# Two-layer attention and retention trunk with convolutional feed-forward and final normalisation

A Trainium2 kernel in Tile, and a series of changes to it. Each change is traced through the code, then its result is given.

The kernel runs two layers of a mixer (attention and retention heads) and a gated feed-forward over 544 columns held as two halves of 272, and ends with a normalisation. Every large product is a block of `main`. Its float32 weights arrive by DMA from the sync queue, are split into a high and a low part in `wh` and `wl`, and are multiplied in three passes into one of two "main" PSUM tiles. Side work (norms, evacuations, attention, retention) is written as generators that `Stream` interleaves with the blocks, choosing pieces by the modelled times in `Clock`. Most SBUF temporaries share the tag "blk" with 51 slots, side products use four "sec" banks, and constants sit in a pool with one slot per tag. Semaphores and slot waits come from the order in which the code emits its reads and writes.

## The inputs

The reference program's inputs, by name, type and shape:

~~~text
x_prompt: float32 [1, 512, 1024]
x_sample: float32 [8, 4, 1024]
cache_win_k: float32 [2, 8, 1024, 8, 64]
cache_win_v: float32 [2, 8, 1024, 8, 64]
state_ret: float32 [2, 8, 4, 128, 128]
state_conv: float32 [2, 8, 2, 5632]
norm1_w: float32 [2, 1024]
w_in: float32 [2, 1024, 3584]
ret_gn_w: float32 [2, 512]
w_out: float32 [2, 1024, 1024]
norm2_w: float32 [2, 1024]
w_up: float32 [2, 1024, 5632]
conv_w: float32 [2, 3, 5632]
conv_b: float32 [2, 5632]
w_down: float32 [2, 2816, 1024]
final_norm_w: float32 [1024]
~~~

## The kernel

This version passes the check below. Parts that the changes do not touch are left out, as marked.

~~~python
from contextlib import ExitStack
import numpy as np
import concourse.bass as bass
import concourse.tile as tile
from concourse import mybir
from concourse._compat import with_exitstack
F32 = mybir.dt.float32
F32R = mybir.dt.float32r
AF = mybir.ActivationFunctionType
OP = mybir.AluOpType
PSUM = bass.MemoryType.PSUM
DEPTH, D, SEQ, NB, T = 2, 1024, 512, 8, 4
PAST = 1024
NT = SEQ + NB * T
HC = NT // 2
PC = SEQ // 2
SC = NB * T // 2
KB = D // 128
ZB = 28
FB = 22
GROUPS = ((0, 5), (5, 10), (10, 14), (14, 18), (18, 22))
EPS = 1e-6
NEG = -1e30
BLK = 562
NBLK = 51
DECAY = [float(np.exp(np.float32(128.0) * np.log1p(-np.exp2(np.float32(-5.0 - h))))) for h in range(4)]
DECAY_S = [float(np.exp(np.float32(4.0) * np.log1p(-np.exp2(np.float32(-5.0 - h))))) for h in range(4)]
CONST = {}
# ... lines 29 to 33 left out
NCONST = _at
P_NORM, P_GN = 0, 40
NPAR = 48
NCONV = 352
EARLY = 640
SEM = {"pe": 0.22, "act": 0.2, "dve": 0.14, "pool": 0.08, "sp": 0.1}
def need(kind, *aps, banks=0):
    return kind, aps, banks
def free_size(ap):
    n = 1
    for d in ap.shape[1:]:
        n *= d
    return n
class Clock:
    def __init__(self):
        self.now = dict.fromkeys(SEM, 0.0)
        self.dma = 0.0
        self.wrote, self.used = {}, {}
    @staticmethod
    def key(ap):
        return ap.tensor.name
    def when(self, eng, aps):
        t = 0.0
        for ap in aps:
            e, end = self.wrote.get(self.key(ap), (eng, 0.0))
            t = max(t, end if e == eng else end + SEM[eng])
        return t
    def issue(self, eng, outs, ins, cost):
        t = max(self.now[eng], self.when(eng, ins))
        for o in outs:
            for e, end in (self.wrote.get(self.key(o), (eng, 0.0)), self.used.get(self.key(o), (eng, 0.0))):
                if e != eng:
                    t = max(t, end + SEM[eng])
        end = t + cost
        self.now[eng] = end
        for i in ins:
            self.used[self.key(i)] = (eng, end)
        for o in outs:
            self.wrote[self.key(o)] = (eng, end)
class Engine:
    def __init__(self, clock, kind, eng):
        self.clock, self.kind, self.eng = clock, kind, eng
    def __getattr__(self, method):
        f = getattr(self.eng, method)
        def call(*args, **kw):
            aps = [a for a in args if isinstance(a, bass.AP)]
            named = {k: a for k, a in kw.items() if isinstance(a, bass.AP)}
            outs, ins = aps[:1], aps[1:] + [a for k, a in named.items() if k != "accum_out"]
            if "accum_out" in named:
                outs.append(named["accum_out"])
            if method == "tensor_tensor_reduce":
                outs.append(ins.pop())
            self.charge(method, outs, ins, args, kw)
            return f(*args, **kw)
        return call
    def charge(self, method, outs, ins, args, kw):
        c, kind = self.clock, self.kind
        n = free_size(outs[0]) if outs else 0
        if method == "dma_start":
            c.now["sp"] = max(c.now["sp"], c.when("sp", ins)) + 0.06
            c.dma = max(c.dma, c.now["sp"] + 0.8) + n * outs[0].shape[0] * 4 / 3.6e5
            c.wrote[c.key(outs[0])] = ("sp", c.dma + 1.0)
            return
        if kind == "pe":
            rows = outs[0].shape[0]
            if method == "transpose":
                cost = max(n, 128) * 2 / 2400
            elif (kw["lhsT"]).dtype == F32R:
                cost = max(n / 2400, 0.107)
            else:
                cost = max(n * 4 / 2400, 0.21) / (1 if rows > 64 else 128 // rows)
            cost += 0.003
        elif kind == "act":
            ptr = sum(free_size(i) == 1 for i in ins[1:])
            cost = 1.3 if method.startswith("preload") else n / 1200 + 0.093 * (1 + ptr)
        elif kind == "dve":
            half = method in ("tensor_scalar", "tensor_copy")
            cost = (n * (0.5 if half else 1) + 66 + (60 if len(ins) > 2 else 0)) / 960
        else:
            cost = 0.1 + n * (2.2 if len(ins) > 1 else 1.0) / 1000
        c.issue(kind, outs, ins, cost)
PACE = 0.4
URGENT = ("evac", "norm", "tail", "ffn", "feed")
class Stream:
    def __init__(self, clock, share):
        self.clock = clock
        self.credit = 0.0
        self.share = share
        self.gens = []
        self.banks = 4
        self.block = 0
    def spawn(self, gen, name, first=None):
        g = [gen, name, first or need("if", lambda: True)]
        if name == "norm":
            self.gens.insert(0, g)
        else:
            self.gens.append(g)
    def _run(self, g):
        t = self.clock.now["pe"]
        try:
            g[2] = next(g[0])
        except StopIteration:
            self.gens.remove(g)
        self.credit -= self.clock.now["pe"] - t
    def _ready(self, g, now):
        kind, aps, banks = g[2]
        if kind == "if":
            return aps[0]()
        if banks > self.banks:
            return False
        if kind == "pe":
            return self.clock.when(kind, aps) <= now
        idle = g[1] in URGENT or self.clock.now[kind] <= now + 0.6
        return idle and self.clock.when(kind, aps) <= now + 0.25
    def one(self, gated):
        now = self.clock.now["pe"]
        piece = None
        for g in self.gens:
            if g[2][0] != "pe":
                if self._ready(g, now):
                    self._run(g)
                    return True
            elif piece is None and (not gated or self.credit > 0 or g[1] == "norm") and self._ready(g, now):
                piece = g
        if piece:
            self._run(piece)
        return piece is not None
    def pump(self, cost=0.0):
        self.credit = min(self.credit + self.share * cost, 4.0)
        while self.one(True):
            pass
    def before(self, aps):
        while self.clock.when("pe", aps) > self.clock.now["pe"] and self.one(False):
            pass
    def until(self, cond):
        while not cond():
            if not self.one(False):
                wait = [g for g in self.gens if g[2][0] != "if" and g[2][2] <= self.banks]
                self._run(min(wait, key=lambda g: self.clock.when(g[2][0], g[2][1])))
    def drain(self, name):
        self.until(lambda: not any(g[1].startswith(name) for g in self.gens))
@with_exitstack
def trunk(ctx: ExitStack, tc: tile.TileContext, xin, w_in, w_out, w_up, w_down, kc, vc, s0, sctx_d, params_d,
          consts_d, rope_d, y_o, kv_o, pret_o, sret_o, conv_o):
    nc = tc.nc
    clock = Clock()
    pe, act, dve, pool, sp = (Engine(clock, k, e) for k, e in (
        ("pe", nc.tensor), ("act", nc.scalar), ("dve", nc.vector), ("pool", nc.gpsimd), ("sp", nc.sync)))
    cpool = ctx.enter_context(tc.tile_pool(name="consts", bufs=1))
    wpool = ctx.enter_context(tc.tile_pool(name="weights", bufs=1))
    work = ctx.enter_context(tc.tile_pool(name="work", bufs=1))
    psum = ctx.enter_context(tc.tile_pool(name="psum", bufs=1, space=PSUM))
    ctx.enter_context(tc.manual_schedule())
    st = Stream(clock, 0.8)
    uid = [0]
    def name(s):
        uid[0] += 1
        return f"{s}_{uid[0]}"
    def blk(shape, dt=F32, s="b"):
        return work.tile(shape, dt, name=name(s), tag="blk", bufs=NBLK)
    def PE(*aps, banks=0):
        return need("pe", *aps, banks=banks)
    def EW(eng, *aps):
        return need(eng, *aps)
    def IF(f):
        return need("if", f)
    def store(dst, src):
        def gen():
            sp.dma_start(dst, src)
            return
            yield
        st.spawn(gen(), "store", EW("sp", src))
    rot = {}
    def rotate(t, tag, bufs):
        ends = rot.setdefault(tag, [])
        if len(ends) >= bufs:
            old = clock.key(ends[len(ends) - bufs])
            last = max(clock.used.get(old, ("pe", 0.0)), clock.wrote.get(old, ("pe", 0.0)), key=lambda v: v[1])
            clock.used[clock.key(t)] = last
        ends.append(t)
        return t
    def sec(shape):
        st.banks -= 1
        return psum.tile(shape, F32, name=name("sec"), tag="sec", bufs=4)
    def done(n=1):
        st.banks += n
    def small(shape, s, bufs):
        return work.tile(shape, F32, name=name(s), tag=s, bufs=bufs)
    main = []
    halves = []
    def add_block(src, nk, rhs, evac, pre=None):
        i = len(main)
        parts = [(0, nk)] if nk <= 4 else [(0, (nk + 1) // 2), ((nk + 1) // 2, nk)]
        main.append(dict(src=src, nk=nk, rhs=rhs, evac=evac, pre=pre, first=len(halves), parts=parts))
        for a, b in parts:
            halves.append((i, a, b))
    raw, split = {}, {}
    def load_w(s):
        if s < len(halves):
            i, a, b = halves[s]
            raw[s] = rotate(wpool.tile([128, b - a, 128], F32, name=name("raw"), tag="raw", bufs=6), "raw", 6)
            sp.dma_start(raw[s], main[i]["src"][:, a:b, :])
    def split_w(s):
        if s < len(halves):
            i, a, b = halves[s]
            if i >= len(main) - KB:
                hi, lo = (blk([128, b - a, 128], F32R, n) for n in ("wh", "wl"))
            else:
                hi, lo = (rotate(wpool.tile([128, b - a, 128], F32R, name=name(n), tag=n, bufs=5), n, 5)
                          for n in ("wh", "wl"))
            w = raw.pop(s)
            act.activation(hi, w, AF.Copy)
            dve.tensor_sub(lo, w, hi.bitcast(F32))
            split[s] = (hi, lo)
    x = [cpool.tile([128, 2, HC], F32, name=f"x{n}") for n in range(KB)]
    par = cpool.tile([128, NPAR], F32, name="par")
    taps = cpool.tile([128, NCONV], F32, name="taps")
    ones = cpool.tile([128, 128], F32, name="ones")
    eps = cpool.tile([128, 1], F32, name="eps")
    cst = [cpool.tile([128, n], F32, name=f"cst{n}") for n in (EARLY, NCONST - EARLY)]
    C = {n: cst[0][:, a:a + w] if a < EARLY else cst[1][:, a - EARLY:a - EARLY + w] for n, (a, w) in CONST.items()}
    ident = C["ident"]
    evacs = []
    def main_bank():
        st.until(lambda: len(evacs) < 2)
        return rotate(psum.tile([128, 2, 512], F32, name=name("ps"), tag="main", bufs=2), "main", 2)
    class Norm:
        def __init__(self, idx):
            self.idx = idx
            self.h, self.l = [], []
            self.acc = self.rstd = None
        def weight(self, n):
            return par[:, P_NORM + self.idx * 8 + n:P_NORM + self.idx * 8 + n + 1]
        def scale(self, n):
            w = self.weight(n)
            h = blk([128, 2, HC], F32R, "xh")
            l = blk([128, 2, HC], F32R, "xl")
            act.activation(h, x[n], AF.Copy, scale=w)
            dve.scalar_tensor_tensor(l, x[n], w, h.bitcast(F32), op0=OP.mult, op1=OP.subtract)
            self.h.append(h)
            self.l.append(l)
        def feed(self, n):
            if n == 0:
                act.preload_act_table_set("natural_log_exp_and_others")
            sq = blk([128, 2, HC], F32, "sq")
            if n == KB - 1:
                act.activation(sq, x[n], AF.Square)
                self.scale(n)
            else:
                self.scale(n)
                act.activation(sq, x[n], AF.Square)
            self.add(n, sq)
        def square(self, n):
            sq = blk([128, 2, HC], F32, "sq")
            if n < 4:
                pool.tensor_mul(sq, x[n], x[n])
            else:
                act.activation(sq, x[n], AF.Square)
            if n == 0:
                self.acc = sq
            else:
                (pool if n < 4 else dve).tensor_add(self.acc, self.acc, sq)
        def later(self, n):
            def gen():
                self.feed(n)
                return
                yield
            st.spawn(gen(), "feed", EW("act", x[n]))
        def ready(self, n=KB):
            st.until(lambda: len(self.h) >= n)
        def add(self, n, sq):
            if n == 0:
                self.acc = sq
            else:
                (dve if n == KB - 1 else pool).tensor_add(self.acc, self.acc, sq)
        def rsqrt(self, ps, shape):
            r, v, t = (blk(shape, F32, s) for s in ("rstd", "var", "tmp"))
            yield EW("act", *ps)
            for c, p in enumerate(ps):
                act.activation(r[:, c], p[:, :HC], AF.Ln, bias=eps, scale=1.0 / D)
            act.activation(r, r, AF.Exp, scale=-0.5)
            for c, p in enumerate(ps):
                dve.tensor_scalar(v[:, c], p[:, :HC], -0.5 / D, -0.5 * EPS, op0=OP.mult, op1=OP.add)
            done(len(ps))
            yield EW("dve", r)
            dve.tensor_mul(t, r, r)
            yield EW("dve", t)
            dve.tensor_mul(t, t, v)
            yield EW("dve", t)
            dve.scalar_tensor_tensor(r, t, 1.5, r, op0=OP.add, op1=OP.mult)
            return r
        def finish(self):
            yield IF(lambda: len(self.h) == KB)
            yield PE(self.acc, banks=2)
            ps = [sec([128, 512]) for c in range(2)]
            for c in range(2):
                pe.matmul(ps[c][:, :HC], lhsT=ones, rhs=self.acc[:, c, :], start=True, stop=True)
            self.acc = None
            self.rstd = yield from self.rsqrt(ps, [128, 2, HC])
    class Last(Norm):
        def part(self, n, c, ps):
            if n == 0:
                if c == 0:
                    act.preload_act_table_set("natural_log_exp_and_others")
                self.parts, self.out, self.sq = 0, [], {}
            if n % 2 == 0:
                self.out.append(blk([128, 2, HC], F32, "yo"))
            xc, o = x[n][:, c], self.out[-1]
            dve.tensor_add(xc, xc, ps)
            st.spawn(self.square(n, c, xc, o), "feed", EW("act", xc))
            if n == KB - 1:
                st.spawn(self.tail(c, self.out), "tail")
        def square(self, n, c, xc, o):
            sq = blk([128, HC], F32, "sq")
            act.activation(sq, xc, AF.Square)
            act.activation(o[:, n % 2], xc, AF.Copy, scale=self.weight(n))
            if n == 0:
                self.acc = sq
            elif n < KB - 2:
                (dve if c else pool).tensor_add(self.acc, self.acc, sq)
            else:
                self.sq[n] = sq
            self.parts += 1
            return
            yield
        def tail(self, c, out):
            yield IF(lambda: self.parts >= KB - 2)
            yield PE(self.acc, banks=1)
            p = sec([128, 512])
            pe.matmul(p[:, :HC], lhsT=ones, rhs=self.acc, start=True, stop=False)
            for n in (KB - 2, KB - 1):
                yield IF(lambda: n in self.sq)
                yield PE(self.sq[n])
                pe.matmul(p[:, :HC], lhsT=ones, rhs=self.sq[n], start=False, stop=n == KB - 1)
            r = yield from self.rsqrt([p], [128, 1, HC])
            for m in (0, 2, 1, 3):
                yield EW("dve", r)
                (pool if m == 1 or c == 0 else dve).tensor_mul(out[m], out[m], r.to_broadcast([128, 2, HC]))
                sp.dma_start(y_o[c, :, 2 * m:2 * m + 2], out[m])
    norms = [[Norm(0), Norm(2)], [Norm(1), Norm(3)], [Last(4)]]
    def rhs_of(norm):
        def get(k):
            norm.ready(k + 1)
            return norm.h[k], norm.l[k]
        return get
    def two(ap, w):
        return ap.rearrange("p (c n) -> p c n", c=2)
    def scaled_out(ps, rstd, dst):
        dve.tensor_mul(two(dst[:, 0:SEQ], PC), ps[:, :, 0:PC], rstd[:, :, 0:PC])
        dve.tensor_mul(two(dst[:, SEQ:NT], SC), ps[:, :, PC:HC], rstd[:, :, PC:HC])
    def rotary_out(ps, cos, sin, half, dst):
        a = blk([128, 2, HC], F32, "ra")
        b = blk([128, 2, HC], F32, "rb")
        dve.tensor_mul(a, ps[:, :, :HC], cos)
        for q in range(0, 128, 2 * half):
            lo, hi = slice(q, q + half), slice(q + half, q + 2 * half)
            dve.tensor_mul(b[lo], ps[hi, :, :HC], sin[hi])
            dve.tensor_mul(b[hi], ps[lo, :, :HC], sin[lo])
        pool.tensor_add(two(dst[:, 0:SEQ], PC), a[:, :, 0:PC], b[:, :, 0:PC])
        pool.tensor_add(two(dst[:, SEQ:NT], SC), a[:, :, PC:HC], b[:, :, PC:HC])
    def rsqrt_small(out, var, n):
        v = small([128, n], "rsv", 2)
        t = small([128, n], "rst", 2)
        act.activation(out, var, AF.Ln, bias=eps)
        act.activation(out, out, AF.Exp, scale=-0.5)
        dve.tensor_scalar(v, var, -0.5, -0.5 * EPS, op0=OP.mult, op1=OP.add)
        yield EW("dve", out)
        dve.tensor_mul(t, out, out)
        dve.tensor_mul(t, t, v)
        dve.scalar_tensor_tensor(out, t, 1.5, out, op0=OP.add, op1=OP.mult)
    def lazy(evac, norm, copy=False):
        def start(ps):
            def gen(ps):
                yield IF(lambda: norm.rstd is not None)
                yield EW("dve", ps, norm.rstd)
                evac(ps)
                if not copy:
                    evacs.pop(0)
            if copy:
                kept = blk([128, 2, HC], F32, "ev")
                act.activation(kept, ps[:, :, :HC], AF.Copy)
                ps = kept
            else:
                evacs.append(ps)
            st.spawn(gen(ps), "evac")
        return start
    class Layer:
        pass
    def rope_tables(L, l, first):
        def load():
            tabs = []
            for j in (first, first + 1):
                t = blk([128, 2, HC], F32, "rope")
                sp.dma_start(t, rope_d[:, j])
                tabs.append(t)
            L.tab[first] = tabs
        return load
    def fold_tables(L, first, norm):
        for t in L.tab[first]:
            pool.tensor_mul(t, t, norm.rstd)
    def att_pair(L, l, hp):
        q, k, v = L.qa[hp], L.ka[hp], L.va[hp]
        yield PE(v, banks=2)
        ps = sec([128, 4, 128])
        for c in range(4):
            pe.transpose(ps[:, c, :], v[:, c * 128:(c + 1) * 128], ident)
        ps2 = sec([32, 128])
        pe.transpose(ps2, v[:, SEQ:NT], ident)
        L.va[hp] = None
        yield EW("act", ps)
        vt = blk([128, 4, 128], F32, "vt")
        act.activation(vt, ps, AF.Copy)
        act.activation(L.vs[:, hp * 128:(hp + 1) * 128], ps2, AF.Copy)
        done(2)
        qs, ks = [], []
        kl = blk([128, SEQ], F32R, "kl")
        for s in range(2):
            r, o = slice(64 * s, 64 * s + 64), slice(64 - 64 * s, 128 - 64 * s)
            kk, qq = blk([128, SEQ], F32R, "kk"), blk([128, SEQ], F32R, "qq")
            yield EW("act", q, k)
            act.activation(qq[r], q[r, :SEQ], AF.Copy)
            act.activation(kk[r], k[r, :SEQ], AF.Copy)
            act.activation(kk[o], k[r, :SEQ], AF.Copy)
            yield EW("dve", qq, kk)
            dve.tensor_sub(qq[o], q[r, :SEQ], qq[r].bitcast(F32))
# ... lines 459 to 513 left out
    def pace(L):
        at = L.base + L.steps * PACE
        L.steps += 1
        return IF(lambda: st.block >= at)
# ... lines 518 to 600 left out
    def load_k(L, l, g, hp):
        L.kt[g, hp] = []
        for i in range(5):
            t = blk([128, 512], F32, "kt")
            sp.dma_start(t, kc[l, g, hp, i])
            L.kt[g, hp].append(t)
    def load_v(L, l, g, j):
        L.vt[g, j] = []
        for i in range(4):
            t = blk([128, 512], F32, "vt")
            sp.dma_start(t, vc[l, g, j, i])
            L.vt[g, j].append(t)
    def split_cat(L, k):
        h = blk([128, 2, HC], F32R, "ch")
        lo = blk([128, 2, HC], F32R, "cl")
        act.activation(h, L.cat[k], AF.Copy)
        dve.tensor_sub(lo, L.cat[k], h.bitcast(F32))
        L.cath[k] = (h, lo)
        L.cat[k] = None
# ... lines 620 to 707 left out
    def ret_gate(L, l, h, on):
        yield PE(on, banks=1)
        ps = sec([128, 4, 128])
        for c in range(4):
            pe.transpose(ps[:, c, :], on[:, c, :], ident)
        yield EW("dve", ps, L.sg[h])
        gw = par[:, P_GN + l * 4 + h:P_GN + l * 4 + h + 1]
        dve.scalar_tensor_tensor(L.cat[h][:, :, 0:PC], ps.rearrange("p (c a) n -> p c (a n)", c=2), gw,
                                 L.sg[h][:, :, 0:PC], op0=OP.mult, op1=OP.mult)
        done()
        L.have.add(("gate", h))
# ... lines 719 to 750 left out
    def ret_state(L, l):
        units = [(h, g) for h in range(4) for g in range(2)]
        bds = []
        for i in range(len(units) + 2):
            if i < len(units):
                h, g = units[i]
                bd = work.tile([96, 4, 128], F32R, name=name("bd"), tag="bd", bufs=3)
# ... lines 758 to 772 left out
    def mixer(l):
        L = Layer()
# ... lines 775 to 782 left out
        def begin():
            st.spawn(norm.finish(), "norm")
            rope_tables(L, l, 2)()
            L.qpad = work.tile([128, 4, NB, 32], F32, name=name("qpad"), tag="qpad", bufs=1)
# ... lines 787 to 790 left out
            def pairs(which):
                for hp in which:
                    yield IF(lambda: ("qa", hp) in L.have)
                    yield from att_pair(L, l, hp)
                L.have.add(("pairs", which))
# ... lines 796 to 809 left out
            def heads():
                for h in range(4):
                    yield IF(lambda: ("qr", h) in L.have)
                    yield from ret_head(L, l, h)
                yield IF(lambda: "ret_sample" in L.have)
                for h in range(4):
                    yield IF(lambda: ("gate", h) in L.have)
                    yield EW("act", L.cat[h])
                    split_cat(L, h)
# ... lines 819 to 822 left out
        def start_ret():
            L.qdp = work.tile([128, 4, NB, 32], F32, name=name("qdp"), tag="qpad2", bufs=1)
            pool.memset(L.qdp, 0.0)
            L.k3 = work.tile([96, 4, 128], F32R, name=name("k3"), tag="k3", bufs=1)
            L.v3 = work.tile([96, 4, 128], F32R, name=name("v3"), tag="v3", bufs=1)
            L.vss = small([32, 4, 128], "vss", 1)
            L.sts = small([32, 4, 32], "sts", 1)
        def va(hp):
            def evac(ps):
                if hp == 0:
                    fold_tables(L, 2, norm)
                L.va[hp] = blk([128, NT], F32, "va")
                scaled_out(ps, norm.rstd, L.va[hp])
                store(kv_o[l, 1, hp], L.va[hp])
            return evac
        def ka(hp):
            def evac(ps):
                L.ka[hp] = blk([128, NT], F32, "ka")
                rotary_out(ps, *L.tab[2], 32, L.ka[hp])
                pool.tensor_copy(L.ks[:, hp, :], L.ka[hp][:, SEQ:])
                store(kv_o[l, 0, hp], L.ka[hp])
            return evac
        def qa(hp):
            def evac(ps):
                L.qa[hp] = blk([128, NT], F32, "qa")
                rotary_out(ps, *L.tab[2], 32, L.qa[hp])
                for s in range(2):
                    r = slice(64 * s, 64 * s + 64)
                    c = (2 * hp + s) * T
                    pool.tensor_copy(L.qpad[r, hp, :, c:c + T],
                                     L.qa[hp][r, SEQ:].rearrange("p (b t) -> p b t", b=NB))
                L.cat[4 + hp] = blk([128, 2, HC], F32, "cat")
                L.have.add(("qa", hp))
                if hp == 2:
                    start_ret()
                if hp == 3:
                    L.tab.pop(2)
                    rope_tables(L, l, 0)()
                    fold_tables(L, 0, norm)
            return evac
        def g(h):
            def evac(ps):
                L.sg[h] = blk([128, 2, HC], F32, "sg")
                dve.tensor_mul(L.sg[h], ps[:, :, :HC], norm.rstd)
                if h == 3:
                    for i in range(4):
                        act.activation(L.sg[i], L.sg[i], AF.Silu)
                    act.preload_act_table_set("natural_log_exp_and_others")
                    L.have.add("sg")
            return evac
        def vr(h):
            def evac(ps):
                L.vr[h] = blk([128, NT], F32, "vr")
                scaled_out(ps, norm.rstd, L.vr[h])
            return evac
        def kr(h):
            def evac(ps):
                L.kr[h] = blk([128, NT], F32, "kr")
                rotary_out(ps, *L.tab[0], 64, L.kr[h])
            return evac
        def qr(h):
            def evac(ps):
                L.qr[h] = blk([128, NT], F32, "qr")
                rotary_out(ps, *L.tab[0], 64, L.qr[h])
                L.cat[h] = blk([128, 2, HC], F32, "catr")
                L.have.add(("qr", h))
                if h == 3:
                    L.tab.pop(0)
            return evac
        rhs = rhs_of(norm)
        order = []
        for hp in range(4):
            order += [(24 + hp, va(hp)), (20 + hp, ka(hp)), (16 + hp, qa(hp))]
        for h in range(4):
            order += [(8 + h, vr(h)), (4 + h, kr(h)), (h, qr(h))]
        for h in range(4):
            order.append((12 + h, g(h)))
        for n, (zb, evac) in enumerate(order):
            add_block(w_in[l, zb], KB, rhs, lazy(evac, norm, l == 0 and n == 0), pre=begin if n == 0 else None)
        def pre_att():
            norm.h, norm.l = [], []
            st.drain(f"att{l}")
            for h in range(4):
                L.s0[h] = []
                for g in range(2):
                    t = blk([128, 4, 128], F32, "s0")
                    sp.dma_start(t, s0[l, h, :, g * 4:g * 4 + 4, :])
                    L.s0[h].append(t)
            L.have.add("s0")
            st.spawn(ret_state(L, l), f"rt{l}", IF(lambda: "ret" in L.have))
        def pre_ret():
            for k in range(4, 8):
                L.cath[k] = None
            st.drain(f"ret{l}")
            L.have.add("ret")
        n2 = norms[l][1]
        def add_att(n):
            return lambda ps: dve.tensor_add(x[n], x[n], ps[:, :, :HC])
        def add_ret(n):
            def evac(ps):
                dve.tensor_add(x[n], x[n], ps[:, :, :HC])
                n2.later(n)
            return evac
        for n in range(KB):
            add_block(w_out[l, n, :, 4:8, :], 4, lambda k: L.cath[4 + k], add_att(n),
                      pre=pre_att if n == 0 else None)
        for n in range(KB):
            add_block(w_out[l, n, :, 0:4, :], 4, lambda k: L.cath[k], add_ret(n), pre=pre_ret if n == 0 else None)
    def ffn(l):
        norm, nxt = norms[l][1], norms[l + 1][0]
        F = Layer()
        F.y, F.g = {}, {}
        rhs = rhs_of(norm)
        def begin():
            st.spawn(norm.finish(), "norm")
            F.ctx, F.last = [], []
            for s in range(2):
                t = blk([128, FB, NB, 2], F32, "ctx")
                sp.dma_start(t, sctx_d[l, :, s * FB:(s + 1) * FB])
                F.ctx.append(t)
                F.last.append(blk([128, FB, 18], F32, "last"))
# ... lines 944 to 987 left out
        def up(s, j):
            def evac(ps):
                evacs.append(ps)
                st.spawn(conv(ps, s, j), "ffn")
            return evac
        def down(n, last):
            def evac(ps):
                dve.tensor_add(x[n], x[n], ps[:, :, :HC])
                if last:
                    nxt.later(n)
            return evac
        def add_up(gi):
            for j in range(*GROUPS[gi]):
                add_block(w_up[l, j], KB, rhs, up(0, j), pre=begin if j == 0 else None)
                add_block(w_up[l, FB + j], KB, rhs, up(1, j))
        def add_down(gi):
            a, b = GROUPS[gi]
            last = gi == len(GROUPS) - 1
            def free():
                st.drain("ffn" if last else "none")
                for j in range(*GROUPS[gi - 1]):
                    F.y.pop(j)
            for n in range(KB):
                add_block(w_down[l, n, :, a:b, :], b - a, lambda k, a=a: F.y[a + k], down(n, last),
                          pre=free if n == 0 and gi else None)
        add_up(0)
        for gi in range(1, len(GROUPS)):
            add_up(gi)
            add_down(gi - 1)
        add_down(len(GROUPS) - 1)
    for l in range(DEPTH):
        mixer(l)
        ffn(l)
    first = norms[0][0]
    act.preload_act_table_set("natural_log_exp_and_others")
    dve.memset(ones, 1.0)
    dve.memset(eps, EPS)
    sp.dma_start(par, params_d[:, :NPAR])
    start = (("x", 0), ("w", 0), ("x", 1), ("w", 2), ("x", 2), ("x", 3), ("w", 1), ("x", 4), ("w", 3), ("x", 5),
             ("x", 6), ("x", 7))
    for what, n in start:
        if what == "x":
            sp.dma_start(x[n], xin[:, n])
        else:
            load_w(n)
    load_w(4)
    load_w(5)
    for what, n in start:
        if what == "x":
            first.scale(n)
            if n < 4:
                first.square(n)
        else:
            split_w(n)
    for n in range(4, KB):
        first.square(n)
    passes = ((0, 0), (0, 1), (1, 0))
    def products(b, ps, k, w, k0):
        r = b["rhs"](k)
        st.before([*w, *r])
        for j, (wi, ri) in enumerate(passes):
            for c in range(2):
                pe.matmul(ps[:, c, :HC], lhsT=w[wi][:, k - k0, :], rhs=r[ri][:, c, :],
                          start=k == 0 and j == 0, stop=k == b["nk"] - 1 and j == 2)
    main[0]["pre"]()
    sp.dma_start(cst[0], consts_d[:, :EARLY])
    ps = [main_bank() for _ in range(2)]
    for k in range(KB):
        if k == 4:
            load_w(6)
            load_w(7)
            split_w(4)
        if k == 6:
            split_w(5)
            split_w(6)
        for n in range(2):
            s = 2 * n + k // 4
            products(main[n], ps[n], k, split[s], k // 4 * 4)
            if k % 4 == 3:
                split.pop(s)
            if k == KB - 1:
                main[n]["evac"](ps[n])
                ps[n] = None
            st.pump(0.7)
    load_w(8)
    load_w(9)
    sp.dma_start(cst[1], consts_d[:, EARLY:])
    sp.dma_start(taps, params_d[:, NPAR:])
    for i, b in enumerate(main[2:-KB]):
        st.block = i + 2
        if b["pre"]:
            b["pre"]()
        ps = main_bank()
        for pi, (a, e) in enumerate(b["parts"]):
            s = b["first"] + pi
            load_w(s + 6)
            split_w(s + 3)
            w = split.pop(s)
            for k in range(a, e):
                products(b, ps, k, w, a)
                st.pump(0.7)
        b["evac"](ps)
        st.pump()
    main[-KB]["pre"]()
    for c in range(2):
        for n, b in enumerate(main[-KB:]):
            s, nk = b["first"], b["nk"]
            if c == 0:
                load_w(s + 6)
                split_w(s + 3)
            ps = main_bank()
            w = split[s]
            for k in range(nk):
                r = b["rhs"](k)
                st.before([*w, *r])
                for j, (wi, ri) in enumerate(passes):
                    pe.matmul(ps[:, 0, :HC], lhsT=w[wi][:, k, :], rhs=r[ri][:, c, :],
                              start=k == 0 and j == 0, stop=k == nk - 1 and j == 2)
                st.pump(0.35)
            norms[DEPTH][0].part(n, c, ps[:, 0, :HC])
            st.pump()
    st.drain("")
def _tables():
    f = np.float32
    lg = np.log1p(-np.exp2(f(-5.0) - np.arange(4, dtype=f))).astype(f)
    out = np.zeros((128, NCONST), f)
    def put(n, a):
        o, w = CONST[n]
        out[:a.shape[0], o:o + w] = a.reshape(a.shape[0], w)
    put("ident", np.eye(128, dtype=f))
    i, j = np.arange(128)[:, None], np.arange(128)[None, :]
    def bias(count):
        c = np.maximum(count, 1).astype(np.float64)
        return np.where(count > 0, 8.0 * np.log(c), NEG).astype(f)
    d = i - j
    four, sixteen = (d % 4 == 0).astype(int), (d % 16 == 0).astype(int)
    far = four + sixteen
    put("pbias", np.concatenate([bias(far), bias(far), bias((d <= 0) + far), bias((d >= 0) * (1 + far))], axis=1))
    t = np.arange(128)[:, None] % 4
    old = np.arange(128)
    pos = np.concatenate([512 + np.arange(512), (old // 4) * 16 + old % 4])[None, :]
    dist = PAST + t - pos
    count = (dist <= 128).astype(int) + ((dist % 4 == 0) & (dist <= 512)) + ((dist % 16 == 0) & (dist <= 2048))
    put("sbias", bias(count))
    nb = np.zeros((128, 2, NB * T), int)
    for g in range(2):
        for q in range(128):
            for tt in range(q % T + 1):
                nb[q, g, (4 * g + q // 32) * T + tt] = 1 + 2 * (tt == q % T)
    put("nbias", bias(nb))
    scale = f(128 ** -0.5)
    diff = (j - i).astype(f)
# ... lines 1140 to 1164 left out
def _chunk(a):
    p = a[..., :SEQ].reshape(a.shape[:-1] + (2, PC))
    s = a[..., SEQ:].reshape(a.shape[:-1] + (2, SC))
    return np.concatenate([p, s], axis=-1)
# ... lines 1169 to 1173 left out
    def w(n):
        m = g[n]
        return m.reshape(DEPTH, m.shape[1] // 128, 128, m.shape[2] // 128, 128).transpose(0, 3, 2, 1, 4)
# ... lines 1177 to 1196 left out
_INS = ["xin", "w_in", "w_out", "w_up", "w_down", "kc", "vc", "s0", "sctx", "params", "consts", "rope"]
_OUTS = {"y_o": (2, 128, KB, HC), "kv_o": (DEPTH, 2, 4, 128, NT), "pret_o": (DEPTH, 4, 128, 128),
         "sret_o": (DEPTH, 4, 128, NB, 128), "conv_o": (DEPTH, 128, 2 * FB, 18)}
def kernel(**inputs):
# ... lines 1201 to 1204 left out
    args = [nc.dram_tensor(n, arrays[n].shape, F32, kind="ExternalInput").ap() for n in _INS]
    args += [nc.dram_tensor(n, s, F32, kind="ExternalOutput").ap() for n, s in _OUTS.items()]
# ... lines 1207 to 1220 left out
~~~

## The check

Each version is built for the chip and then run in the instruction-level simulator with its race detector on. The run must end, and the outputs must be finite and agree with the reference within bounds. A version can fail by a data race (a PSUM bank conflict among them), a semaphore race, a deadlock, NaN or inf, wrong values, a read of memory that it has not written, or a refusal by the build. The simulator fills memory that was never written with NaN and refuses most reads of bytes that still belong to an earlier tile. Tile gives a tile its slot at its first write; tiles of one tag take their slots in the order in which the code first writes them, while other ready work may be reordered; a deadlock over slots is found when the kernel is built.

## Change 1, to the kernel above

~~~diff
--- before.py
+++ after.py
@@ -250,7 +250,7 @@
     taps = cpool.tile([128, NCONV], F32, name="taps")
     ones = cpool.tile([128, 128], F32, name="ones")
     eps = cpool.tile([128, 1], F32, name="eps")
-    cst = [cpool.tile([128, n], F32, name=f"cst{n}") for n in (EARLY, NCONST - EARLY)]
+    cst = [cpool.tile([128, n], F32, name="cst") for n in (EARLY, NCONST - EARLY)]
     C = {n: cst[0][:, a:a + w] if a < EARLY else cst[1][:, a - EARLY:a - EARLY + w] for n, (a, w) in CONST.items()}
     ident = C["ident"]
     evacs = []
@@ -306,22 +306,16 @@
                 self.acc = sq
             else:
                 (dve if n == KB - 1 else pool).tensor_add(self.acc, self.acc, sq)
-        def rsqrt(self, ps, shape):
-            r, v, t = (blk(shape, F32, s) for s in ("rstd", "var", "tmp"))
-            yield EW("act", *ps)
-            for c, p in enumerate(ps):
-                act.activation(r[:, c], p[:, :HC], AF.Ln, bias=eps, scale=1.0 / D)
-            act.activation(r, r, AF.Exp, scale=-0.5)
-            for c, p in enumerate(ps):
-                dve.tensor_scalar(v[:, c], p[:, :HC], -0.5 / D, -0.5 * EPS, op0=OP.mult, op1=OP.add)
-            done(len(ps))
+        def rsqrt(self, c, ps, r, v, t):
+            act.activation(r[:, c], ps[:, :HC], AF.Ln, bias=eps, scale=1.0 / D)
+            act.activation(r[:, c], r[:, c], AF.Exp, scale=-0.5)
+            dve.tensor_scalar(v[:, c], ps[:, :HC], -0.5 / D, -0.5 * EPS, op0=OP.mult, op1=OP.add)
             yield EW("dve", r)
-            dve.tensor_mul(t, r, r)
+            dve.tensor_mul(t[:, c], r[:, c], r[:, c])
             yield EW("dve", t)
-            dve.tensor_mul(t, t, v)
+            dve.tensor_mul(t[:, c], t[:, c], v[:, c])
             yield EW("dve", t)
-            dve.scalar_tensor_tensor(r, t, 1.5, r, op0=OP.add, op1=OP.mult)
-            return r
+            dve.scalar_tensor_tensor(r[:, c], t[:, c], 1.5, r[:, c], op0=OP.add, op1=OP.mult)
         def finish(self):
             yield IF(lambda: len(self.h) == KB)
             yield PE(self.acc, banks=2)
@@ -329,7 +323,12 @@
             for c in range(2):
                 pe.matmul(ps[c][:, :HC], lhsT=ones, rhs=self.acc[:, c, :], start=True, stop=True)
             self.acc = None
-            self.rstd = yield from self.rsqrt(ps, [128, 2, HC])
+            r, v, t = (blk([128, 2, HC], F32, s) for s in ("rstd", "var", "tmp"))
+            for c in range(2):
+                yield EW("act", ps[c])
+                yield from self.rsqrt(c, ps[c], r, v, t)
+                done()
+            self.rstd = r
     class Last(Norm):
         def part(self, n, c, ps):
             if n == 0:
@@ -365,7 +364,10 @@
                 yield IF(lambda: n in self.sq)
                 yield PE(self.sq[n])
                 pe.matmul(p[:, :HC], lhsT=ones, rhs=self.sq[n], start=False, stop=n == KB - 1)
-            r = yield from self.rsqrt([p], [128, 1, HC])
+            yield EW("act", p)
+            r, v, t = (blk([128, 1, HC], F32, s) for s in ("rstd", "var", "tmp"))
+            yield from self.rsqrt(0, p, r, v, t)
+            done()
             for m in (0, 2, 1, 3):
                 yield EW("dve", r)
                 (pool if m == 1 or c == 0 else dve).tensor_mul(out[m], out[m], r.to_broadcast([128, 2, HC]))
@@ -403,19 +405,23 @@
         dve.scalar_tensor_tensor(out, t, 1.5, out, op0=OP.add, op1=OP.mult)
     def lazy(evac, norm, copy=False):
         def start(ps):
-            def gen(ps):
+            def gen(ps=ps):
+                if copy:
+                    raw_ps = blk([128, 2, HC], F32, "ev")
+                    yield EW("act", ps)
+                    act.activation(raw_ps, ps[:, :, :HC], AF.Copy)
+                    ps = raw_ps
+                    evacs.pop(0)
+                    yield IF(lambda: norm.rstd is not None)
+                    yield EW("dve", ps, norm.rstd)
+                    evac(ps)
+                    return
                 yield IF(lambda: norm.rstd is not None)
                 yield EW("dve", ps, norm.rstd)
                 evac(ps)
-                if not copy:
-                    evacs.pop(0)
-            if copy:
-                kept = blk([128, 2, HC], F32, "ev")
-                act.activation(kept, ps[:, :, :HC], AF.Copy)
-                ps = kept
-            else:
-                evacs.append(ps)
-            st.spawn(gen(ps), "evac")
+                evacs.pop(0)
+            evacs.append(ps)
+            st.spawn(gen(), "evac")
         return start
     class Layer:
         pass
@@ -1053,26 +1059,23 @@
     sp.dma_start(cst[0], consts_d[:, :EARLY])
     ps = [main_bank() for _ in range(2)]
     for k in range(KB):
-        if k == 4:
+        if k == KB // 2:
             load_w(6)
             load_w(7)
             split_w(4)
-        if k == 6:
-            split_w(5)
-            split_w(6)
         for n in range(2):
-            s = 2 * n + k // 4
-            products(main[n], ps[n], k, split[s], k // 4 * 4)
-            if k % 4 == 3:
-                split.pop(s)
-            if k == KB - 1:
-                main[n]["evac"](ps[n])
-                ps[n] = None
+            products(main[n], ps[n], k, split[2 * n + k // 4], k // 4 * 4)
             st.pump(0.7)
     load_w(8)
     load_w(9)
+    split_w(5)
+    split_w(6)
     sp.dma_start(cst[1], consts_d[:, EARLY:])
     sp.dma_start(taps, params_d[:, NPAR:])
+    for n in range(2):
+        main[n]["evac"](ps[n])
+    del ps
+    st.pump()
     for i, b in enumerate(main[2:-KB]):
         st.block = i + 2
         if b["pre"]:
~~~

The change gives both cst tiles one name, computes rsqrt per half, defers the copying evacuation, and moves the early splits without popping split. Two things are to be checked: whether cst[0] and cst[1] can both be live in a pool of bufs=1, and whether the wh and wl slots of the first halves are free for split_w(5) and split_w(6).

The eight tiles of `x` come from one call in `cpool` with bufs=1 and are all live together, so there a tile's name serves as its tag. `name="cst"` puts both constant tiles on one tag with one slot. `sp.dma_start(cst[0], consts_d[:, :EARLY])` takes it before the opening loop. ident and pbias are 128 + 512 = 640 = `EARLY` columns, and `att_pair` reads ident for every pair.

`sp.dma_start(cst[1], consts_d[:, EARLY:])` follows the loop and needs that slot. cst[0] leaves it only after the transposes of pair 1, which wait for ("qa", 1), the evacuation of main[5]. That block reads halves 10 and 11, and `load_w(10)` and `load_w(11)` stand behind the waiting DMA on the sync queue. SP waits for cst[0], cst[0] for PE, PE for raw[10], and raw[10] for SP.

`wh` and `wl` have five slots each, held by halves 0 to 4. The loop emits the last reads of halves 0 to 3, so four come free for two splits; entries left in `split` add no access.

Verdict: it deadlocks.

Result: the version deadlocked.

~~~text
DeadlockException: Deadlock detected!
Tile cst_82 (needed by I-317, InstDMACopy from kernel.py::87) is waiting for a slot of tag 'cst' (without tag= or offset=, a tile's tag is its name) of pool 'consts' (bufs=1); all of that tag's slots are held by cst_81.
If the tiles on a line above must be live at the same time, raise bufs= for their tag or give some of them another tag.
  line 1210, in kernel: with tile.TileContext(nc) as tc:
~~~

## Change 2, to the kernel above

~~~diff
--- before.py
+++ after.py
@@ -306,22 +306,16 @@
                 self.acc = sq
             else:
                 (dve if n == KB - 1 else pool).tensor_add(self.acc, self.acc, sq)
-        def rsqrt(self, ps, shape):
-            r, v, t = (blk(shape, F32, s) for s in ("rstd", "var", "tmp"))
-            yield EW("act", *ps)
-            for c, p in enumerate(ps):
-                act.activation(r[:, c], p[:, :HC], AF.Ln, bias=eps, scale=1.0 / D)
-            act.activation(r, r, AF.Exp, scale=-0.5)
-            for c, p in enumerate(ps):
-                dve.tensor_scalar(v[:, c], p[:, :HC], -0.5 / D, -0.5 * EPS, op0=OP.mult, op1=OP.add)
-            done(len(ps))
+        def rsqrt(self, c, ps, r, v, t):
+            act.activation(r[:, c], ps[:, :HC], AF.Ln, bias=eps, scale=1.0 / D)
+            act.activation(r[:, c], r[:, c], AF.Exp, scale=-0.5)
+            dve.tensor_scalar(v[:, c], ps[:, :HC], -0.5 / D, -0.5 * EPS, op0=OP.mult, op1=OP.add)
             yield EW("dve", r)
-            dve.tensor_mul(t, r, r)
+            dve.tensor_mul(t[:, c], r[:, c], r[:, c])
             yield EW("dve", t)
-            dve.tensor_mul(t, t, v)
+            dve.tensor_mul(t[:, c], t[:, c], v[:, c])
             yield EW("dve", t)
-            dve.scalar_tensor_tensor(r, t, 1.5, r, op0=OP.add, op1=OP.mult)
-            return r
+            dve.scalar_tensor_tensor(r[:, c], t[:, c], 1.5, r[:, c], op0=OP.add, op1=OP.mult)
         def finish(self):
             yield IF(lambda: len(self.h) == KB)
             yield PE(self.acc, banks=2)
@@ -329,7 +323,12 @@
             for c in range(2):
                 pe.matmul(ps[c][:, :HC], lhsT=ones, rhs=self.acc[:, c, :], start=True, stop=True)
             self.acc = None
-            self.rstd = yield from self.rsqrt(ps, [128, 2, HC])
+            r, v, t = (blk([128, 2, HC], F32, s) for s in ("rstd", "var", "tmp"))
+            for c in range(2):
+                yield EW("act", ps[c])
+                yield from self.rsqrt(c, ps[c], r, v, t)
+                done()
+            self.rstd = r
     class Last(Norm):
         def part(self, n, c, ps):
             if n == 0:
@@ -365,7 +364,10 @@
                 yield IF(lambda: n in self.sq)
                 yield PE(self.sq[n])
                 pe.matmul(p[:, :HC], lhsT=ones, rhs=self.sq[n], start=False, stop=n == KB - 1)
-            r = yield from self.rsqrt([p], [128, 1, HC])
+            yield EW("act", p)
+            r, v, t = (blk([128, 1, HC], F32, s) for s in ("rstd", "var", "tmp"))
+            yield from self.rsqrt(0, p, r, v, t)
+            done()
             for m in (0, 2, 1, 3):
                 yield EW("dve", r)
                 (pool if m == 1 or c == 0 else dve).tensor_mul(out[m], out[m], r.to_broadcast([128, 2, HC]))
@@ -403,19 +405,23 @@
         dve.scalar_tensor_tensor(out, t, 1.5, out, op0=OP.add, op1=OP.mult)
     def lazy(evac, norm, copy=False):
         def start(ps):
-            def gen(ps):
+            def gen(ps=ps):
+                if copy:
+                    raw_ps = blk([128, 2, HC], F32, "ev")
+                    yield EW("act", ps)
+                    act.activation(raw_ps, ps[:, :, :HC], AF.Copy)
+                    ps = raw_ps
+                    evacs.pop(0)
+                    yield IF(lambda: norm.rstd is not None)
+                    yield EW("dve", ps, norm.rstd)
+                    evac(ps)
+                    return
                 yield IF(lambda: norm.rstd is not None)
                 yield EW("dve", ps, norm.rstd)
                 evac(ps)
-                if not copy:
-                    evacs.pop(0)
-            if copy:
-                kept = blk([128, 2, HC], F32, "ev")
-                act.activation(kept, ps[:, :, :HC], AF.Copy)
-                ps = kept
-            else:
-                evacs.append(ps)
-            st.spawn(gen(ps), "evac")
+                evacs.pop(0)
+            evacs.append(ps)
+            st.spawn(gen(), "evac")
         return start
     class Layer:
         pass
@@ -1053,26 +1059,26 @@
     sp.dma_start(cst[0], consts_d[:, :EARLY])
     ps = [main_bank() for _ in range(2)]
     for k in range(KB):
-        if k == 4:
+        if k == KB // 2:
             load_w(6)
             load_w(7)
             split_w(4)
-        if k == 6:
-            split_w(5)
-            split_w(6)
         for n in range(2):
             s = 2 * n + k // 4
             products(main[n], ps[n], k, split[s], k // 4 * 4)
             if k % 4 == 3:
                 split.pop(s)
-            if k == KB - 1:
-                main[n]["evac"](ps[n])
-                ps[n] = None
             st.pump(0.7)
     load_w(8)
     load_w(9)
+    split_w(5)
+    split_w(6)
     sp.dma_start(cst[1], consts_d[:, EARLY:])
     sp.dma_start(taps, params_d[:, NPAR:])
+    for n in range(2):
+        main[n]["evac"](ps[n])
+    del ps
+    st.pump()
     for i, b in enumerate(main[2:-KB]):
         st.block = i + 2
         if b["pre"]:
~~~

The change computes rsqrt one half at a time, makes the copying evacuation a spawned piece, and moves split_w(5), split_w(6) and the first two evacuations behind the opening loop. Two things are to be checked: whether fold_tables in va(0) still precedes the rotary_out of ka(0), and whether self.rstd and each done() come only after the last access they stand for.

By the clock's charges the last add into `acc` ends at 15.2 µs. PE passes that plus its 0.22 of `SEM` near the first product of k = 7, so `finish` issues its two matmuls there and at most two products of 0.70 µs remain. `Clock.key` names whole tiles, so the second half's Ln waits for the first half's last VectorE write of r. Its Exp ends past 19 µs, while PE stands at no more than 18.0 at the `st.pump()` behind the evacuations: rstd is None there.

That pump emits va(0)'s copy and pops one of two `evacs` entries. For main[2], `rotate` charges the first matmul behind the copy's read of ps[0] plus 0.22, so raw_ps counts as ready from then on. Both pieces then wait on one rstd, and `one` scans `gens` from the front, where va(0) stands ahead of ka(0), so its fold is emitted first. In layer 1, without a copy, va(0)'s bank ends a block earlier.

In `rsqrt` both reads of a bank precede the first yield, and `done()` follows the generator: two banks and two calls in `finish`, one and one in `tail`. `self.rstd = r` follows both halves' `scalar_tensor_tensor`.

Verdict: it passes the check.

Result: the version passed the check.

## Change 3, on top of change 2

~~~diff
--- before.py
+++ after.py
@@ -250,7 +250,7 @@
     taps = cpool.tile([128, NCONV], F32, name="taps")
     ones = cpool.tile([128, 128], F32, name="ones")
     eps = cpool.tile([128, 1], F32, name="eps")
-    cst = [cpool.tile([128, n], F32, name=f"cst{n}") for n in (EARLY, NCONST - EARLY)]
+    cst = [cpool.tile([128, n], F32, name="cst") for n in (EARLY, NCONST - EARLY)]
     C = {n: cst[0][:, a:a + w] if a < EARLY else cst[1][:, a - EARLY:a - EARLY + w] for n, (a, w) in CONST.items()}
     ident = C["ident"]
     evacs = []
~~~

The change gives the two constant tiles in cst the single name "cst" in place of a name built from each tile's width. Two things are to be checked: whether Clock.key, which reads tensor.name, still keeps separate records for the two tiles, and whether cst[1] can be written while cst[0] is still to be read through ident, given bufs=1 in cpool.

`Clock.key` feeds only `wrote` and `used`, the modelled times by which pieces are chosen. A shared record would give readers of ident the second DMA's time in place of the first's. That can shift pieces in the emitted order, but the cycle below does not depend on such a shift, so this place does not decide the result.

`cpool` has bufs=1 and neither tile passes `tag=`. The eight `x` tiles live together in that pool under eight names, so the name is the tag, and two tiles called "cst" share one slot. `sp.dma_start(cst[0], consts_d[:, :EARLY])` fills it before the opening loop. `att_pair` reads ident only after ("qa", hp) is in `L.have`, and qa(0) is main[2], behind the loop.

`sp.dma_start(cst[1], consts_d[:, EARLY:])` stands before main[2] and waits for the slot. `tc.manual_schedule()` makes the sync queue issue its DMAs in the order written, so `load_w(10)` and `load_w(11)` behind it do not start. They carry main[5], the block of qa(1). Without it pair 1 never transposes with ident, cst[0] keeps the slot, and the DMA of cst[1] waits without end.

Verdict: it deadlocks.

Result: the version deadlocked.

~~~text
DeadlockException: Deadlock detected!
Tile cst_82 (needed by I-317, InstDMACopy from kernel.py::87) is waiting for a slot of tag 'cst' (without tag= or offset=, a tile's tag is its name) of pool 'consts' (bufs=1); all of that tag's slots are held by cst_81.
If the tiles on a line above must be live at the same time, raise bufs= for their tag or give some of them another tag.
  line 1213, in kernel: with tile.TileContext(nc) as tc:
~~~
